# A change to a kernel

A Trainium2 kernel in Tile. Each change is traced through the code before it is run; then its result is given, and at the end why.

## The inputs

From the reference program:

~~~python
D_MODEL = 1024
BATCH = 1
SEQ = 512
DEPTH = 1
HEAD_DIM = 64
N_META = 16
BLOCK = 128
NEG_INF = -1e30
SWA_WINDOW = 128
SWA_Q_HEADS = 8
SWA_KV_HEADS = 2
SWA_GROUP = SWA_Q_HEADS // SWA_KV_HEADS
FOX_HEADS = 8
LRU_WIDTH = D_MODEL // 2
LRU_BLOCKS = 8
LRU_BLOCK_DIM = LRU_WIDTH // LRU_BLOCKS
CONV_WIDTH = 4
LRU_C = 8.0
REL_BUCKETS = 32
REL_MAX_DIST = 128
D_FF = ((-(-8 * D_MODEL // 3)) + 255) // 256 * 256
N_BRANCH = 3
SPLIT_SIZES = (
    SWA_Q_HEADS * HEAD_DIM,
    SWA_KV_HEADS * HEAD_DIM,
    SWA_KV_HEADS * HEAD_DIM,
    FOX_HEADS * HEAD_DIM,
    FOX_HEADS * HEAD_DIM,
    FOX_HEADS * HEAD_DIM,
    FOX_HEADS,
    LRU_WIDTH,
    LRU_WIDTH,
    N_BRANCH * D_MODEL,
)
IN_COLS = sum(SPLIT_SIZES)
M_HEADS = 4
M_HEAD_DIM = 128
M_WIDTH = M_HEADS * M_HEAD_DIM
CHUNK = 64
D_HEADS = 4
D_HEAD_DIM = 64
D_V_DIM = 2 * D_HEAD_DIM
D_WIDTH = D_HEADS * D_V_DIM
ROPE_THETA = 500000.0
ROPE_DIM = D_HEAD_DIM // 4
Q_BLOCK = 128
N_GROUPS = 4
TOP_K = 2
EPS = 1e-6
def setup_inputs(seed=0):
    out = dict(first_inputs(seed))
    for name, value in second_inputs(seed + 1).items():
        if name != "x":
            out[name + "_2"] = value
    return out
def setup_inputs(seed=0):
    import zlib
    import numpy as np
    out = dict(_drawn_inputs(seed))
    spreads = {}
    factors = {'norm_mix': 3.549,
     'swa_sinks': 64.0,
     'lru_b_r': 8.0,
     'lru_b_i': 8.0,
     'norm1_w_2': 4.739,
     'b_igate_2': 193.353,
     'conv_b_2': 52.608,
     'mlstm_norm_w_2': 18.208,
     'q_norm_w_2': 7.626,
     'k_norm_w_2': 8.0,
     'lam_q1_2': 50.616,
     'lam_k1_2': 50.544,
     'lam_q2_2': 8.0,
     'lam_k2_2': 6.194,
     'subln_w_2': 16.701,
     'b_rg_2': 20.962,
     'b_re_2': 26.088,
     'norm2_w_2': 4.766}
    for name, (base, spread) in spreads.items():
        noise = np.random.default_rng([zlib.crc32(name.encode()), seed]).standard_normal(out[name].shape)
        drawn = base * np.exp(spread * noise) if base else spread * noise
        out[name] = __import__('jax').numpy.asarray(drawn.astype(out[name].dtype))
    for name, factor in factors.items():
        out[name] = (out[name] * factor).astype(out[name].dtype)
    return out
~~~

## The kernel

This version passes the check below. Parts that the changes do not touch are left out, as marked.

~~~python
import math
from collections import deque
from contextlib import ExitStack
import numpy as np
import concourse.bass as bass
import concourse.tile as tile
from concourse import mybir
from concourse._compat import with_exitstack
FT = mybir.dt.float32
FR = mybir.dt.float32r
I32 = mybir.dt.int32
AF = mybir.ActivationFunctionType
OP = mybir.AluOpType
AX = mybir.AxisListType
ET = mybir.EngineType
D = 1024
# ... lines 17 to 20 left out
NE = 32
# ... lines 22 to 30 left out
DIFF = (4, 2, 4, 4)
NQ = NE // 4
NX = 16
# ... lines 34 to 40 stand in the diff
    k = w.shape[0] // 128
    return w[:, cols].reshape(k, 128, len(cols)).transpose(1, 0, 2)
def _unit(w, cols, kts=None):
    a = _ka(w, list(cols))
    return a if kts is None else a[:, kts]
# ... lines 46 to 51 left out
C2 = dict(qm=0, km=512, vm=1024, om=1536, i=2048, f=2052, qd=2056, kd=2568, vd=3080, gm=3592, gd=4616)
# ... lines 53 to 55 left out
def _plan():
    plan = []
    def add(name, units, n, f):
        plan.append((name, units, n, f))
    def pair(name, key, cols0, cols1, k=8):
        add(name, 2, k * 128, lambda I: np.stack([_unit(I[key], cols0), _unit(I[key], cols1)], 1))
# ... lines 62 to 114 left out
    def bmat(name, key, c0):
        for c in range(2):
            add(name, 2, 1024, lambda I, c=c: np.stack(
                [_unit(I[key], _r(c0, 512), slice(4 * c, 4 * c + 2)),
                 _unit(I[key], _r(c0, 512), slice(4 * c + 2, 4 * c + 4))], 1))
# ... lines 120 to 126 left out
    for key in ("vm", "om"):
        for h in range(2):
            c = C2[key] + 256 * h
            pair(key, "w_in_2", _r(c, 128), _r(c + 128, 128))
    def gates2(key):
        for j in range(4):
            c = C2[key] + 256 * j
            pair("g2", "w_in_2", _r(c, 128), _r(c + 128, 128))
    def branch2(key):
        for j in range(2):
            add("br2", 2, 1024, lambda I, j=j, key=key: np.stack(
                [_unit(I[key], _r(512 * j, 256)), _unit(I[key], _r(512 * j + 256, 256))], 1))
# ... lines 139 to 144 left out
    for q in range(NQ):
        four = EXPERTS[4 * q:4 * q + 4]
        for k in range(8):
            add("gu", 1, 2048, lambda I, four=four, r=slice(128 * k, 128 * k + 128): np.concatenate(
                [I[key][e][r] for e in four for key in ("w_gate_2", "w_up_2")], 1))
# ... lines 150 to 153 left out
    return plan
# ... lines 155 to 164 left out
LATE = slice(COFF["mnw"][0], COFF["mnw"][0] + D)
# ... lines 166 to 173 left out
def _layout(inp):
    I = {}
    for k, v in inp.items():
        a = np.asarray(v)
        I[k] = a[0] if (a.ndim > 1 and a.shape[0] == 1) else a
    plan = _plan()
    ws = np.zeros((len(plan), 128, 2048), np.float32)
    for n, (name, units, fl, f) in enumerate(plan):
# ... lines 182 to 215 left out
    seq = I["rel_bias_table"][_bucket(dist)].transpose(0, 2, 1).copy()
    seq[np.broadcast_to(((dist < 0) | (dist >= 128))[:, None], seq.shape)] = -BIG
    bd = np.zeros((128, 2, 4, 128), np.float32)
    for j, key in enumerate(("lru_w_r", "lru_w_i")):
        for b in range(8):
            r = 64 * (b % 2)
            bd[r:r + 64, j, b // 2, r:r + 64] = I[key][b]
# ... lines 223 to 226 left out
class Bg:
    def __init__(self):
        self.q = deque()
    def add(self, gen):
        self.q.append(gen)
        return gen
    def tick(self, n=1):
        for _ in range(n):
            while self.q:
                try:
                    next(self.q[0])
                    break
                except StopIteration:
                    self.q.popleft()
    def finish(self, gen=None):
        while self.q and (gen is None or gen in self.q):
            self.tick()
class Later:
    def __init__(self):
        self.active = []
    def add(self, gen):
        self.active.append(gen)
        self.step(gen)
        return gen
# ... lines 251 to 255 left out
    def tick(self):
        for g in list(self.active):
            self.step(g)
    def finish(self, gen=None):
        while self.active and (gen is None or gen in self.active):
            self.tick()
def pipe(items, depth, every=1):
# ... lines 263 to 265 left out
    while items or active:
# ... lines 267 to 271 left out
        if items and len(active) < depth and n % every == 0:
            g = items.pop(0)
            try:
                next(g)
                active.append(g)
# ... lines 277 to 281 left out
def tile_kernel(ctx: ExitStack, tc: tile.TileContext, ws, ada, c_d, hT_d, cst_d, seq_d, bd_d, wr_d, pos_d, out):
    nc = tc.nc
    V, S, G, PE = nc.vector, nc.scalar, nc.gpsimd, nc.tensor
    cpool = ctx.enter_context(tc.tile_pool(name="cpool", bufs=1))
# ... lines 286 to 289 left out
    mpool = ctx.enter_context(tc.tile_pool(name="mpool", bufs=2))
    dpool = ctx.enter_context(tc.tile_pool(name="dpool", bufs=1, space=bass.MemoryType.DRAM))
    psum = ctx.enter_context(tc.tile_pool(name="psum", bufs=1, space=bass.MemoryType.PSUM))
    mctx = ctx.enter_context(ExitStack())
    mctx.enter_context(tc.manual_schedule())
    bank = [psum.tile([128, 512], FT, name=f"bank{i}") for i in range(8)]
    B = lambda shape, dt=FT, name="b": bpool.tile(shape, dt, name=name, tag="B")
    SM = lambda shape, dt=FT, name="s": spool.tile(shape, dt, name=name, tag="S")
    TN = lambda shape, dt=FT, name="t": tpool.tile(shape, dt, name=name, tag="T")
    ST = lambda shape, dt=FT, name="st": tpool.tile(shape, dt, name=name, tag="ST", bufs=4)
# ... lines 300 to 308 left out
    def C(name, a=0, b=None):
        o, w = COFF[name]
        return cst[:, o + a:o + (w if b is None else b)]
    jp = SM([128, 128], I32, name="jp")
    G.iota(jp, pattern=[[1, 128]], base=0, channel_multiplier=-1)
    ident = cpool.tile([128, 128], FT, name="ident")
    V.tensor_scalar(ident, jp, 0.0, None, op0=OP.is_equal)
# ... lines 316 to 320 left out
    plan = _plan()
    units = []
    for n, (name, nu, fl, _) in enumerate(plan):
        if name not in ("gu", "dn"):
            for j in range(nu):
                units.append((n, j, fl, name))
    class Stream:
        WR, PARTS = 3, 3
        def __init__(self, order):
            self.order = order
# ... lines 331 to 341 stand in the diff
        def load(self):
            key = kind, n = self.order[self.lp]
            t = self.slots.popleft()
            if kind == "a":
                self.queue.dma_start(t, ada[n])
            else:
                _, nu, fl, _ = plan[n]
                self.queue.dma_start(t[:, :nu * fl], ws[n][:, :nu * fl])
            self.raw[key] = t
            self.lp += 1
        def first(self):
            t = self.slots.popleft()
            self.raw[self.order[0]] = t
# ... lines 355 to 362 left out
            for j in range(2):
                self.done[j] = self.used[j] = self.parts.popleft()
                parts.append(self.done[j])
            self.sp = 2
            for n, (j, c) in enumerate(hs):
# ... lines 368 to 370 left out
                S.copy(h[:, c], v[:, j, c])
                V.tensor_sub(l[:, c], v[:, j, c], h[:, c].bitcast(FT))
            self.free(self.order[0])
        def need(self, key):
            while key not in self.raw:
                self.load()
        def fill(self):
# ... lines 378 to 384 stand in the diff
            t = self.raw["w", n][:, j * fl:(j + 1) * fl]
            h, l = self.used[self.sp] = self.parts.popleft()
            S.copy(h[:, :fl], t)
            eng.tensor_sub(l[:, :fl], t, h[:, :fl].bitcast(FT))
            self.done[self.sp] = (h[:, :fl], l[:, :fl])
            self.sp += 1
            if self.sp == len(units) or units[self.sp][0] != n:
                self.free(("w", n))
        def next(self):
# ... lines 394 to 397 left out
            return self.done.pop(u)
        def ahead(self):
            self.fill()
            while self.parts and self.sp < len(units):
                self.split()
            self.fill()
        def lend(self, parts):
            n = len(self.parts)
            self.more(0, parts)
            self.lent = list(self.parts)[n:]
        def release(self, u, keep=0):
            t = self.used.pop(u)
            if any(t is x for x in self.lent):
                if len(self.lent) > keep:
                    self.lent = [x for x in self.lent if x is not t]
                    return
            self.parts.append(t)
        def end(self):
            for u in sorted(self.used):
                if u < self.up:
                    self.parts.append(self.used.pop(u))
    bg = Bg()
    n_ada = 24
    n_wo = [name for name, *_ in plan].index("wo")
# ... lines 422 to 431 stand in the diff
    def ada_chunk(n):
        st.need(("a", n))
        raw = st.raw["a", n].rearrange("p (j k) -> p j k", j=2)
        for j in range(2):
            V.tensor_tensor_reduce(raw[:, j], raw[:, j], c_all, 1.0, 0.0, op0=OP.mult, op1=OP.add,
                                   accum_out=mod[:, 2 * n + j:2 * n + j + 1])
        st.free(("a", n))
# ... lines 439 to 443 left out
    def unit(k, ahead=True):
        wh, wl = st.next()
        if ahead:
            st.ahead()
        return wh.rearrange("p (k c) -> p k c", k=k), wl.rearrange("p (k c) -> p k c", k=k)
    def after():
        st.end()
        n = units[st.up - 1][0]
        if units[st.up][0] != n and n in ada_at:
            ada_chunk(ada_at[n])
    later = Later()
    def slack(n):
        for _ in range(n):
            yield
    def tick():
        later.tick()
        bg.tick()
    def mm3(outs, wh, wl, rh, rl, nk, first=True, last=True, mid=True):
        for k in range(nk):
            for ps, sl in outs:
                PE.matmul(ps, lhsT=wh(k), rhs=rh(k, sl), start=first and k == 0, stop=False)
            for ps, sl in outs:
                PE.matmul(ps, lhsT=wh(k), rhs=rl(k, sl), start=False, stop=False)
            for ps, sl in outs:
                PE.matmul(ps, lhsT=wl(k), rhs=rh(k, sl), start=False, stop=last and k == nk - 1)
            if mid and k % 2 == 1 and k < nk - 1:
                tick()
# ... lines 471 to 473 left out
    def unitA(ah, al, outs_of, k=8):
# ... lines 475 to 477 left out
        tick()
        after()
        return [o[0] for o in outs]
    def pairA(ah, al, prep=lambda k: None, fin=lambda k: None, ts=ALL):
        us = [unit(8, False) for _ in range(2)]
        ps = [DB() for _ in range(2)]
        prep(0)
        for k in range(8):
# ... lines 486 to 488 left out
            for (wh, wl), p in zip(us, ps):
# ... lines 490 to 492 left out
            if k == 6:
                st.ahead()
        after()
        return ps
    def matB(ah, al, evac, prep=None, fin=None):
# ... lines 498 to 501 left out
        for c in range(4):
            wh, wl = unit(2, not prep)
            if prep:
# ... lines 505 to 508 left out
                st.ahead()
            for i in range(4):
# ... lines 511 to 516 left out
                tick()
# ... lines 518 to 521 left out
        for _ in rsqrt_steps(out_t, ms, tmp):
# ... lines 523 to 525 left out
        V.tensor_scalar(a.bitcast(I32), ms.bitcast(I32), 1, None, op0=OP.logical_shift_right)
        V.tensor_scalar(out_t.bitcast(I32), a.bitcast(I32), -1.0, 1597463007.0, op0=OP.mult, op1=OP.add)
        for _ in range(3):
# ... lines 529 to 532 left out
    def split(hi, lo, src, scale=None):
        if scale is None:
            S.copy(hi, src)
            V.tensor_sub(lo, src, hi.bitcast(FT))
        else:
            S.mul(hi, src, scale)
            V.scalar_tensor_tensor(lo, src, scale, hi.bitcast(FT), op0=OP.mult, op1=OP.subtract)
# ... lines 540 to 543 left out
    def sum_rows(pb, c0, parts, n=4, off=0, first=True, last=True):
        for j, a in enumerate(parts):
            for i in range(n):
                PE.matmul(pb[:, c0 + i:c0 + i + 1], lhsT=a[:, off + 128 * i:off + 128 * i + 128], rhs=ones,
                          start=first and i == j == 0, stop=last and j == len(parts) - 1 and i == n - 1)
    def log1p_exp_neg_abs(out_t, x, tmp):
        e, z, z2 = tmp
        S.activation(e, x, AF.Abs)
        S.activation(e, e, AF.Exp, scale=-1.0)
        V.tensor_scalar(z, e, 2.0, None, op0=OP.add)
# ... lines 554 to 559 left out
        V.tensor_scalar(out_t, out_t, 2.0, 2.0, op0=OP.mult, op1=OP.add)
        V.tensor_mul(out_t, out_t, z)
    def log_sigmoid(out_t, x, tmp):
        S.activation(tmp, x, AF.Abs)
        S.activation(tmp, tmp, AF.Exp, scale=-1.0)
        S.activation(tmp, tmp, AF.Ln, bias=1.0)
        V.scalar_tensor_tensor(out_t, x, 0.0, tmp, op0=OP.min, op1=OP.subtract)
# ... lines 567 to 572 left out
    XS = slice(NM, T)
# ... lines 574 to 579 left out
    halves = st.first()
    for k in range(0, 8, 2):
        nc.sync.dma_start(hT[k // 4][:, k % 4:k % 4 + 2], hT_d[:, k:k + 2])
        if k < 6:
            next(halves)
# ... lines 585 to 588 left out
    def v_prep(k):
        if k == 3:
            for _ in halves:
# ... lines 592 to 601 left out
    first = pairA(v_h, v_l, v_prep, v_fin, XS)
# ... lines 603 to 605 left out
    V.tensor_scalar(r5[0][:, :5], bank[4][:, :5], 1.0 / D, EPS, op0=OP.mult, op1=OP.add)
    rsqrt(r5[1][:, :5], r5[0][:, :5], (r5[2][:, :5], r5[3][:, :5]))
    first += unitA(v_h, v_l, one_bank)
# ... lines 609 to 611 left out
    S.copy(rb[:, NM:], bank[5])
    S.copy(rb[:, :NM], bank[6][:, :NM])
# ... lines 614 to 616 left out
    for t in range(3):
        qa_out(t, first[t])
    ut = {}
    def u_tiles():
        for k in range(9):
            if k < 8:
                t = ut[k] = SM([128, T], name="ut")
                V.scalar_tensor_tensor(t, X(hT, k), C("nm", k, k + 1), rb, op0=OP.mult, op1=OP.mult)
                S.copy(X(uh, k), t)
            yield
            if k:
                V.tensor_sub(X(ul, k - 1), ut.pop(k - 1), X(uh, k - 1).bitcast(FT))
    ug = later.add(u_tiles())
# ... lines 630 to 640 left out
    vm = mpool.tile([16, 128], FT, name="vm", tag="vm", bufs=1)
    def to_natural(p, dst_x, dst_m, r=None):
        t = SM([128, T], name="vt")
        for h in range(2):
            S.copy(t[:, HALF[h]], p[h])
# ... lines 646 to 652 left out
        if r is None:
            S.copy(dst_x, qv)
# ... lines 655 to 658 left out
    later.add(to_natural(unitA(v_h, v_l, two_banks), vx, vm, r5[1]))
    later.finish(ug)
    oa_h = B([128, 4, 512], FR, name="oah")
    oa_l = B([128, 4, 512], FR, name="oal")
    def swa_item(t, i):
        ps, pt, po = [bank[4], bank[5]], [bank[4][:, 256:], bank[5][:, 256:]], bank[6 + t % 2]
        w = 144 if i == 0 else 256
        k0 = 0 if i == 0 else NM + 128 * (i - 1)
        for a in range(2):
            r = slice(64 * a, 64 * a + 64)
            PE.matmul(ps[a][:, :w], lhsT=qa[r, t, 128 * i:128 * i + 128], rhs=ka[r, k0:k0 + w],
# ... lines 670 to 674 left out
        for a in range(2):
            h = t + 4 * a
            V.tensor_tensor_reduce(s[:, a, :w], ps[a][:, :w], nbias[:, h, 256 - w:], 1.0,
# ... lines 678 to 680 left out
        for a in range(2):
            S.activation(s[:, a, :w], s[:, a, :w], AF.Exp, bias=nm[:, a:a + 1], scale=-1.0, accum_out=rs[:, a:a + 1])
# ... lines 683 to 700 left out
        for a, copy in ((0, S.copy), (1, V.tensor_copy)):
            if i == 0:
                copy(pT[:NM, a, 0], ptv[a][:NM, 0])
                copy(pT[:, a, 1], ptv[a][:, 1])
            else:
                copy(pT[:, a], ptv[a])
        yield
        yield from slack(SWA[1])
        for b in range(2):
            for a in range(2):
                r = slice(64 * a, 64 * a + 64)
                if b == 0:
                    vv, pp = (vm[:, r], pT[:NM, a, 0]) if i == 0 else (vx[:, i - 1, r], pT[:, a, 0])
# ... lines 714 to 725 left out
    vfm = mpool.tile([16, 512], FT, name="vfm", tag="vfm", bufs=1)
    for t in range(4):
        S.mul(qf[:, t], uX(), -0.125)
    for t in range(4):
        p = uT()
        for h in range(2):
            S.copy(kf[:, t, HALF[h]], p[h])
# ... lines 733 to 742 left out
    V.tensor_tensor_scan(cum, l2, lf, 0.0, op0=OP.mult, op1=OP.add)
# ... lines 744 to 746 left out
    def load_cum(p):
        for a in range(2):
            h = 2 * p + a
            ncb[h] = SM([128, T], name="ncb")
            G.dma_start(ncb[h], bass.AP(tensor=cum_d.tensor, offset=cum_d.offset + h * T, ap=[[0, 128], [1, T]]))
    load_cum(0)
    for t in range(4):
        later.add(to_natural(uT(), vfx[:, :, 128 * t:128 * t + 128], vfm[:, 128 * t:128 * t + 128]))
    later.finish()
    bg.finish(swa)
    of_h = B([128, 4, 512], FR, name="ofh")
    of_l = B([128, 4, 512], FR, name="ofl")
    def fox_item(p, i):
        ps, pt, pm, po = [bank[2], bank[3]], [bank[4], bank[5]], bank[6], bank[7]
# ... lines 761 to 765 left out
        for a in range(2):
            r = slice(64 * a, 64 * a + 64)
            q = qf[r, p, off:off + 128]
            PE.matmul(ps[a][:, :nx], lhsT=q, rhs=kf[r, p, NM:NM + nx], start=True, stop=True)
        PE.matmul(pm[:, :32], lhsT=qf[:, p, off:off + 128], rhs=kfm[:, p], start=True, stop=True)
        cbm = mpool.tile([128, 2, 128], FT, name="cbm", tag="cbm")
# ... lines 772 to 776 left out
        for a in range(2):
# ... lines 778 to 781 left out
            if i:
                V.tensor_tensor_reduce(s[a][:, NM:dg], ps[a][:, :off], nb[:, NM:dg], 1.0, m0,
                                       op0=OP.add, op1=OP.min, accum_out=sm[:, 10 + a:11 + a])
                m0 = sm[:, 10 + a:11 + a]
            V.tensor_tensor_reduce(s[a][:, dg:dg + 128], ps[a][:, off:nx], cbm[:, a], 1.0, m0,
                                   op0=OP.add, op1=OP.min, accum_out=sm[:, a:a + 1])
        yield
        for a in range(2):
            S.activation(s[a][:, :dg + 128], s[a][:, :dg + 128], AF.Exp, bias=sm[:, a:a + 1], scale=-1.0,
# ... lines 791 to 803 left out
        pM = mpool.tile([16, 256], FT, name="fxpm", tag="fxpm")
# ... lines 805 to 828 left out
    def branch_units(g, oh, ol, acc_to, done=None):
# ... lines 830 to 907 left out
        V.tensor_scalar(w, w, 0.044715, 1.0, op0=OP.mult, op1=OP.add)
        V.tensor_mul(w, w, y)
        yield
        S.activation(w, w, AF.Tanh, scale=math.sqrt(2.0 / math.pi))
        yield
        V.scalar_tensor_tensor(dst, w, 1.0, y, op0=OP.add, op1=OP.mult)
# ... lines 914 to 947 left out
    G.dma_start(c_all, bass.AP(tensor=c_d.tensor, offset=c_d.offset, ap=[[0, 128], [1, D]]))
# ... lines 949 to 952 left out
    def squares(src, t, parts, scale=1.0):
        sq = SM([128, 512], name="sq")
        S.activation(sq, src, AF.Square, scale=scale)
# ... lines 956 to 996 left out
        S.activation(w, y, AF.Tanh, scale=0.5)
        V.scalar_tensor_tensor(w, w, 1.0, y, op0=OP.add, op1=OP.mult)
# ... lines 999 to 1088 left out
    V.tensor_scalar(kk, kk, 12582912.0, None, op0=OP.subtract)
# ... lines 1090 to 1175 left out
    def qk_evac(dst, wname, col):
# ... lines 1177 to 1202 left out
        def f(i, p):
# ... lines 1204 to 1207 left out
            if i == 3:
                later.add(all_out())
# ... lines 1210 to 1213 left out
    for b in range(2):
        for c in range(4):
            if not b:
                us.append((st.up, *unit(2)))
            wh, wl = us[c][1:]
            for i in (2 * b, 2 * b + 1):
# ... lines 1220 to 1229 left out
                tick()
                if c == 3:
                    evac(i, qd[i])
            if b:
                st.release(us[c][0])
                st.ahead()
# ... lines 1236 to 1238 left out
        for _ in second_half:
            pass
    later.add(x1_tiles())
    matB(z_h, z_l, qk_evac(kT, "kn", C("kc")))
    matB(z_h, z_l, lambda i, p: S.copy(vd[:, i], p))
    later.finish()
# ... lines 1245 to 1247 left out
    held = set()
# ... lines 1249 to 1258 left out
        V.tensor_scalar(ok, m[0], lmax, None, op0=OP.is_lt)
# ... lines 1260 to 1266 left out
        for _ in range(OUT_SLACK):
# ... lines 1268 to 1278 left out
    def diff_item(h, i):
        ps, pt, po = [bank[2], bank[3]], bank[4], bank[5 + i % 2]
        n = 128 * (i + 1)
        off = 128 * i
        for a in range(2):
            r = slice(64 * a, 64 * a + 64)
            PE.matmul(ps[a][:, :n], lhsT=qT[r, h, off:off + 128], rhs=kT[r, h, :n], start=True, stop=True)
# ... lines 1286 to 1288 left out
        for a in range(2):
            V.tensor_tensor_reduce(s[a][:, :n], ps[a][:, :n], mbig[:, 384 - off:512], 1.0, 3.0e38,
                                   op0=OP.add, op1=OP.min, accum_out=sm[:, a:a + 1])
        yield
        for a in range(2):
            S.activation(s[a][:, :n], s[a][:, :n], AF.Exp, bias=sm[:, a:a + 1], scale=-1.0, accum_out=sm[:, 2 + a:3 + a])
# ... lines 1295 to 1305 left out
        aT = SM([128, 512], name="dfa")
        S.copy(aT[:, :n], pt[:, :n])
        yield
        yield from slack(DIFF[1])
        for b in range(i + 1):
            PE.matmul(po[:, 128 * h:128 * h + 128], lhsT=aT[:, 128 * b:128 * b + 128],
                      rhs=vd[:, b, 128 * h:128 * h + 128], start=b == 0, stop=b == i)
        if h == 3:
            later.add(diff_out(i, po))
# ... lines 1315 to 1319 left out
    def conv_silu(p, c, dst):
        cw = lambda i: C("cw2", 4 * c + i, 4 * c + i + 1)
        y = SM([128, 512], name="cy")
        S.activation(y, p, AF.Identity, bias=C("cb2", c, c + 1), scale=cw(3))
        if c < 4:
            xp = SM([128, 512], name="cx")
            S.copy(xp, p)
# ... lines 1327 to 1343 left out
        S.activation(w, y, AF.Tanh, scale=0.5)
        yield
        yield
        V.scalar_tensor_tensor(dst, w, 1.0, y, op0=OP.add, op1=OP.mult)
    for h in range(4):
        later.add(conv_silu(zX(), h, qm[:, h]))
        later.add(conv_silu(zX(), 4 + h, km[:, h]))
# ... lines 1351 to 1355 left out
    def mlstm_gates(p):
# ... lines 1357 to 1361 left out
        S.activation(ftmp, ftmp, AF.Exp, scale=-1.0)
        S.activation(ftmp, ftmp, AF.Ln, bias=1.0)
        yield
        yield
        V.scalar_tensor_tensor(fg, Fc, 0.0, ftmp, op0=OP.min, op1=OP.subtract)
        V.memset(ftmp, 1.0)
        yield
        V.tensor_tensor_scan(Fc, ftmp, fg, 0.0, op0=OP.mult, op1=OP.add)
# ... lines 1370 to 1372 left out
        V.tensor_tensor_scan(fg, ftmp, ig, 0.0, op0=OP.mult, op1=OP.max)
# ... lines 1374 to 1380 left out
        S.activation(Fc, Fc, AF.Exp, scale=-1.0)
# ... lines 1382 to 1390 left out
    later.add(mlstm_gates(zX()))
    v1 = B([128, 4, 4, 129], name="v1")
    V.memset(v1[:, :, :, 128:129], 1.0)
    def v_natural(p, h):
        t = SM([128, 512], name="vt")
        S.copy(t, p)
# ... lines 1397 to 1403 left out
        S.copy(v1[:, :, h, :128], q.rearrange("p (i c) -> p i c", i=4))
    for h in range(4):
        later.add(v_natural(zX(), h))
    om = B([128, 4, 512], name="om")
    for h in range(4):
        S.activation(om[:, h], zX(), AF.Tanh, scale=0.5)
# ... lines 1410 to 1413 left out
    def mlstm_head(h):
        nM = SM([128, 512], name="nM")
        G.dma_start(nM, bass.AP(tensor=nm_d.tensor, offset=nm_d.offset + 512 * h, ap=[[0, 128], [1, 512]]))
        yield
        sT = []
        for j in range(4):
            n = 512 - 128 * j
            ps = bank[2 + j % 2]
            PE.matmul(ps[:, :n], lhsT=km[:, h, 128 * j:128 * j + 128], rhs=qm[:, h, 128 * j:], start=True, stop=True)
# ... lines 1423 to 1426 left out
            V.scalar_tensor_tensor(w[:, :n], ps[:, :n], MS, w[:, :n], op0=OP.mult, op1=OP.mult)
            G.affine_select(w[:, :128], w[:, :128], pattern=[[1, 128]], compare_op=OP.is_ge, fill=0.0, base=0,
                            channel_multiplier=-1)
            sT.append(w)
# ... lines 1431 to 1443 left out
        later.add(mlstm_out(h, pn))
# ... lines 1445 to 1463 left out
        V.reduce_sum(m[0], sq, axis=AX.X)
# ... lines 1465 to 1479 left out
    bg.finish(diff)
    later.finish()
# ... lines 1482 to 1484 left out
    bg.finish(mls)
    later.finish()
# ... lines 1487 to 1498 left out
    G.iota(ioi, pattern=[[1, 512]], base=0, channel_multiplier=0)
# ... lines 1500 to 1503 left out
    for i, (p, b) in enumerate((([[256, 8], [32, 4]], 0), ([[256, 8], [0, 4]], 256), ([[0, 8], [-32, 4]], 96),
# ... lines 1505 to 1518 left out
    h_d = dpool.tile([4, 128, D], FT, name="h_d")
    o_d = out[0].rearrange("(i p) c -> i p c", i=4)
    wr2 = SM([128, 8, 36], name="wr2")
    st.more(MORE0, 0)
    def x2_tile(t, p):
# ... lines 1524 to 1527 left out
        else:
            sums.append(SM([128, 512], name="sq"))
# ... lines 1530 to 1532 left out
            sum_rows(bank[7], 0, sums[:1], last=False)
# ... lines 1534 to 1537 left out
        if t == 7:
            sum_rows(bank[7], 0, sums[1:], first=False)
            r4.append(row_scale(bank[7]))
# ... lines 1541 to 1545 left out
        (S.copy if t % 2 else V.tensor_copy)(row, q)
# ... lines 1547 to 1551 left out
    def row_scale(pb):
        ms, y, a, b = small4()
        V.tensor_scalar(ms, pb[:, :4], 1.0 / D, EPS, op0=OP.mult, op1=OP.add)
# ... lines 1555 to 1558 left out
        V.scalar_tensor_tensor(y, b, 1.5, y, op0=OP.add, op1=OP.mult)
        return y
    gh, gh2 = (TN([128, 16], name="gh")[:, :8] for _ in range(2))
    for t in range(8):
# ... lines 1563 to 1565 left out
        st.end()
# ... lines 1567 to 1575 left out
            S.activation(gh2[:, :1], ones, AF.Sqrt)
        later.add(x2_tile(t, p))
    later.finish()
# ... lines 1579 to 1584 stand in the diff
        h = TN([128, 16], FR, name="two")[:, :x.shape[1]]
        G.tensor_copy(h, x)
        G.tensor_copy(dst[:, :, 0], h.bitcast(FT))
# ... lines 1588 to 1590 left out
    o, _ = COFF["mnw"]
    gate = [cst[:, o + 512 * k:o + 512 * k + 512] for k in range(2)]
    for k in range(2):
        for j in range(4):
            PE.matmul(bank[2 + k][:, 128 * j:128 * j + 128],
                      lhsT=gh[:, 4 * k + j:4 * k + j + 1].to_broadcast([128, 128]), rhs=ident, start=True, stop=True)
        S.copy(gate[k], bank[2 + k])
# ... lines 1598 to 1606 stand in the diff
        if used[0] + n > 528 or not sc:
            sc.append(SM([128, 528], name="rs"))
            used[0] = 0
# ... lines 1610 to 1614 left out
        elif len(dims) == 3:
            r = r.rearrange("p (a b c) -> p a b c", a=dims[0], b=dims[1])
        return r
    def last(x, n):
# ... lines 1619 to 1624 left out
    def first_max(x, n, j, oh=None):
        mx, d, s = R(4), R(4, n), R(4, n)
        V.reduce_max(mx, x, axis=AX.X)
        V.tensor_sub(d, x, last(mx, n))
        V.scalar_tensor_tensor(s, d, 0.0, iom[:, None, :n].to_broadcast([128, 4, n]), op0=OP.is_ge, op1=OP.mult)
        V.tensor_reduce(j, s, axis=AX.X, op=OP.min)
        if oh is not None:
            V.tensor_tensor(oh, iom[:, None, :n].to_broadcast([128, 4, n]), last(j, n), op=OP.is_equal)
        return mx, d
    lg, gi, goh, oh1 = R(4, 36), R(4), R(4, 4), R(4, 8)
    V.tensor_mul(lg, pl, last(r4, 36))
    V.tensor_add(lg, lg, C("brt")[:, None, :].to_broadcast([128, 4, 36]))
    _, gd = first_max(lg[:, :, 0:4], 4, gi, goh)
# ... lines 1638 to 1642 left out
    V.reduce_sum(es, tmp, axis=AX.X)
    m1, _ = first_max(es, 8, js[:, 0], oh1)
    V.scalar_tensor_tensor(es2, oh1, -3.0e38, es, op0=OP.mult, op1=OP.add)
    m2, _ = first_max(es2, 8, js[:, 1])
    ex, wk = R(4), R(8)
    V.scalar_tensor_tensor(ek, js, 4.0, gi[:, None, :].to_broadcast([128, 2, 4]), op0=OP.mult, op1=OP.add)
# ... lines 1649 to 1655 stand in the diff
        PE.matmul(pt, lhsT=every, rhs=cnt_h[:, i], start=i == 0, stop=i == 3)
    for ps in (before, placed):
        PE.matmul(ps, lhsT=upper, rhs=cnt_h, start=True, stop=False)
# ... lines 1659 to 1665 stand in the diff
    tot, more, since, dist = R(32), R(33), R(32), R(32)
    V.memset(more[:, :1], 0.0)
    V.tensor_scalar(more[:, 1:], pt, -16.0, 1.0 - 2.0 ** -10, op0=OP.add, op1=OP.mult)
    V.tensor_scalar(more[:, 1:], more[:, 1:], LOTS, LOTS, op0=OP.add, op1=OP.subtract)
    V.tensor_tensor_scan(since, more[:, :32], inner_e, 0.0, op0=OP.add, op1=OP.mult)
    V.tensor_add(dist, since, more_e)
    place, far = R(4, 32), R(4, 32)
    V.scalar_tensor_tensor(far, before, 32.0, over(dist), op0=OP.is_ge, op1=OP.mult)
    V.tensor_add(place, far, placed)
    def slot_of(place):
        prod, slot = R(2, 4, 32), R(2, 4)
        V.tensor_mul(prod, oh, place[:, None].to_broadcast([128, 2, 4, 32]))
        V.reduce_sum(slot, prod, axis=AX.X)
        return slot
    slot, end, past = slot_of(place), R(2, 4), R(2, 4)
    V.tensor_scalar(end, js, 1001.0, 256.0, op0=OP.add, op1=OP.mult)
    V.tensor_tensor(past, slot, end, op=OP.is_ge)
    V.scalar_tensor_tensor(slot, past, 8192.0, slot, op0=OP.mult, op1=OP.add)
    def slots_of(slot):
        slot = slot.rearrange("p a b -> p (a b)")
        sa, sb, tf = R(8), R(8), R(8, 16)
        V.tensor_scalar(sa, slot, 1.0 / 128, -127.0 / 256, op0=OP.mult, op1=OP.add)
        V.tensor_scalar(sa, sa, MAGIC, MAGIC, op0=OP.add, op1=OP.subtract)
# ... lines 1689 to 1700 left out
    def by_slot(ps, ohb, tk):
        for n in range(8):
            PE.matmul(ps, lhsT=ohb[n // 4][:, n % 4], rhs=tk(n), start=n == 0, stop=n == 7)
    def values(w, ps):
        V.reduce_sum(w, ps.rearrange("p (v a) -> p a v", v=2), axis=AX.X)
# ... lines 1706 to 1710 left out
    inv = bank[2][:, :16]
    by_slot(inv, ohb, lambda n: tk[:, n, 0])
    keep_busy(2)
    hidx = cpool.tile([128, 16], I32, name="hidx")
    r4s, w_s = (cpool.tile([128, 16], FT, name=n) for n in ("r4s", "w_s"))
    V.tensor_scalar(hidx, inv, float(NONE), None, op0=OP.add)
# ... lines 1717 to 1730 stand in the diff
    tkn = SM([128, 8, 2, 16], FR, name="tk")
    spread_a(V, tkn, tf, tok[:, :, 1:3])
    inv2 = bank[3][:, :32]
    by_slot(inv2, ohb, lambda n: tkn[:, n].rearrange("p v a -> p (v a)"))
    values(r4s, inv2)
    lot, lot_f, lot_i = R(8, 4, 4), R(32), cpool.tile([128, 32], I32, name="lot")
    upto = R(32)
    V.tensor_add(upto, since, more[:, 1:])
    V.tensor_scalar(io9, io[:, :32], 32.0, None, op0=OP.mult)
    V.tensor_tensor(lot, io9[:, None, :4, None].to_broadcast([128, 8, 4, 4]),
                    upto.rearrange("p (q j) -> p q j", j=4)[:, :, None, :].to_broadcast([128, 8, 4, 4]), op=OP.is_ge)
    V.reduce_sum(lot_f, lot.rearrange("p q t j -> p (q t) j"), axis=AX.X)
    V.tensor_scalar(lot_i, lot_f, 3.0, 512.0, op0=OP.min, op1=OP.mult)
# ... lines 1744 to 1750 stand in the diff
        V.reciprocal(pg, pg)
        V.tensor_scalar(m1, ex, 1.0, None, op0=OP.add)
        V.reciprocal(m1, m1)
        V.tensor_mul(wk[:, :4], pg, m1)
        V.tensor_mul(wk[:, 4:], wk[:, :4], ex)
# ... lines 1756 to 1762 stand in the diff
        return nc.values_load(ap, engines=engines, min_val=0, max_val=hi,
                              skip_runtime_bounds_check_because="clamped on the chip")
# ... lines 1765 to 1770 stand in the diff
        V.memset(one32, 1.0)
        V.tensor_scalar(lim, since, -1.0, 128.0, op0=OP.mult, op1=OP.add)
        V.tensor_scalar(lim, lim, 0.0, 32.0, op0=OP.max, op1=OP.add)
        V.tensor_sub(left, tot, lim)
        V.tensor_scalar(left, left, 0.0, None, op0=OP.max)
        V.tensor_scalar(n_p, left, 127.0 / 2, 1.0 / 128, op0=OP.add, op1=OP.mult)
        V.tensor_scalar(n_p, n_p, MAGIC, MAGIC, op0=OP.add, op1=OP.subtract)
        yield
        V.tensor_tensor_scan(to_p, one32, n_p, 0.0, op0=OP.mult, op1=OP.add)
# ... lines 1780 to 1782 left out
        V.tensor_tensor(far, rank, over(lim), op=OP.is_lt)
        V.scalar_tensor_tensor(place, far, 8192.0, rank, op0=OP.mult, op1=OP.add)
        V.scalar_tensor_tensor(left, from_p, 128.0, lim, op0=OP.mult, op1=OP.subtract)
        V.tensor_add(place, place, over(left))
# ... lines 1787 to 1791 left out
        tks = []
        for k in range(2):
            t = SM([128, 4, 5, 16], FR, name="tk5")
# ... lines 1795 to 1801 stand in the diff
        values(w_s2, inv[:, 48:])
        yield
        here, past, w_e = R(NX, 32), R(NX, 32), R(32)
# ... lines 1805 to 1810 left out
        for dst, x, a, b in ((ex_w, next_e, 12.0 / 256, n_dense - 12.0), (ex_j, more_e, -16.0, 1536.0)):
            V.tensor_scalar(w_e, x, a, b, op0=OP.mult, op1=OP.add)
            V.tensor_mul(past, here, w_e[:, None].to_broadcast([128, NX, 32]))
# ... lines 1814 to 1822 stand in the diff
                          start=True, stop=True)
            for t in range(4):
                n, s = 4 * h + t, p[:, 128 * t:128 * t + 128]
                if t % 2:
                    V.tensor_scalar(x[:, n], s, a1[:, 8 + n:9 + n], MOD(3, n), op0=OP.mult, op1=OP.add)
                else:
                    S.activation(x[:, n], s, AF.Identity, bias=MOD(3, n), scale=a1[:, 8 + n:9 + n])
    def act(p):
        a = mpool.tile([128, 256], FT, name="ea", tag="cbm")
        S.activation(a, p[:, :256], AF.Tanh, scale=0.5)
# ... lines 1833 to 1862 stand in the diff
            c = slice(32 * j, 32 * j + 32)
# ... lines 1864 to 1920 stand in the diff
    mctx.close()
    n_any = vload(any_i[0:1, 0:1], 1)
    with tc.For_i(0, n_any, 1) as _:
        n_x = vload(nx_i[0:1, 0:1], NX)
        with tc.For_i(0, n_x, 1) as i:
            raws = list(st.slots)[:3]
            vw = vload(ex_w[0:1, bass.ds(i, 1)], len(plan) - 12, [ET.SP])
            vj = vload(ex_j[0:1, bass.ds(i, 1)], 1536, [ET.SP])
            for c in range(3):
                for k in range(4):
                    nc.sync.dma_start(raws[c][:, 512 * k:512 * k + 512],
                                      ws[bass.ds(vw + (4 * c + k), 1), :, bass.ds(vj, 512)].rearrange("o p c -> p (o c)"))
            idx, sw = TN([128, 16], I32, name="idx")[:, :1], TN([128, 16], name="sw")[:, :2]
# ... lines 1934 to 1946 stand in the diff
                    PE.matmul(bank[2 + h], lhsT=aT[:, k], rhs=raws[2][:, 512 * n:512 * n + 512], start=k == 0, stop=k == 1)
                V.scalar_tensor_tensor(y[:, 512 * h:512 * h + 512], bank[2 + h], sw[:, 1:], gate[h], op0=OP.mult, op1=OP.mult)
            scatter(y, idx)
_INS = ["ws", "ada", "c", "hT", "cst", "seq", "bd", "wr", "pos"]
_OUTS = [((1, SEQ, D), "float32")]
def kernel(**inputs):
# ... lines 1953 to 1959 left out
    for name in _INS:
        a = laid[name]
        arrays[f"in_{name}_dram"] = a
        args.append(nc.dram_tensor(f"in_{name}_dram", a.shape, _mybir.dt.from_np(a.dtype), kind="ExternalInput").ap())
    for i, (shape, dtype) in enumerate(_OUTS):
        dt = _mybir.dt.from_np(np.dtype(dtype))
        args.append(nc.dram_tensor(f"out_{i}_dram", shape, dt, kind="ExternalOutput").ap())
# ... lines 1967 to 1970 left out
~~~

## The check

Each version is built for the chip and then run in the instruction-level simulator with its race detector on. The run must end, and the outputs must be finite and agree with the reference within bounds. A version can fail by a data race, a semaphore race, a deadlock, NaN or inf, wrong values, a read of memory that it has not written, or a refusal by the build. The simulator fills memory that was never written with NaN and refuses most reads of bytes that still belong to an earlier tile. Tile gives a tile its slot at its first write; tiles of one tag take their slots in the order in which the code first writes them, while other ready work may be reordered; a deadlock over slots is found when the kernel is built.

## Change 1, to the kernel above

~~~diff
--- before.py
+++ after.py
@@ -34,7 +34,7 @@
 NONE = 1024
 MAGIC = 12582912.0
 LOTS = 32 * MAGIC
-MORE0 = 7
+MORE0, EARLY = 7, 3
 Z1 = (1, 0, 0, 1, 2, 2, 2)
 Z2 = ((1, 1, 1, 1, 1, 0, 0, 0), (0, 0, 1, 0, 0, 2, 2, 2))
 def _ka(w, cols):
@@ -331,11 +331,14 @@
             self.lp = self.sp = self.up = 0
             self.hold, self.queue = False, nc.sync
             self.raw, self.done, self.used = {}, {}, {}
+            self.early, self.left = [], 0
             self.slots = deque(wpool.tile([128, 2048], FT, name=f"wr{i}") for i in range(self.WR))
             parts = [wpool.tile([128, 2, 1024], FR, name="wp", tag="P", bufs=self.PARTS) for _ in range(self.PARTS)]
             self.parts = deque([t[:, 0], t[:, 1]] for t in parts)
         def more(self, slots, parts):
-            self.slots.extend(B([128, 2048], name="wb") for _ in range(slots))
+            new = [B([128, 2048], name="wb") for _ in range(slots)]
+            self.slots.extend(new)
+            self.early.extend(new)
             for _ in range(parts):
                 t = B([128, 2, 1024], FR, name="wp")
                 self.parts.append([t[:, 0], t[:, 1]])
@@ -378,7 +381,12 @@
             while self.lp < len(self.order) and self.slots and not self.hold:
                 self.load()
         def free(self, key):
-            self.slots.append(self.raw.pop(key))
+            t = self.raw.pop(key)
+            if self.left and any(t is x for x in self.early):
+                self.left -= 1
+                self.early = [x for x in self.early if x is not t]
+            else:
+                self.slots.append(t)
         def split(self, eng=V):
             n, j, fl, name = units[self.sp]
             self.need(("w", n))
@@ -422,10 +430,18 @@
     ada_at = {n_wo + n: n for n in range(n_ada)}
     order = []
     n_dense = [name for name, *_ in plan].index("gu")
-    for n in range(len(plan)):
+    for n in range(n_dense):
         order.append(("w", n))
         if n - 2 in ada_at:
             order.append(("a", ada_at[n - 2]))
+    fours = [(q, n_dense + 12 * q) for q in range(NQ)]
+    jobs = []
+    for q, n in fours:
+        jobs += [(q, n + k) for k in range(8)]
+        if q:
+            jobs += [(q - 1, n - 4 + k) for k in range(4)]
+    jobs += [(NQ - 1, n + 8 + k) for k in range(4)]
+    order += [("w", n) for _, n in jobs]
     st = Stream(order)
     c_all = cst[:, LATE]
     mod = cpool.tile([128, 48], FT, name="mod")
@@ -1579,6 +1595,7 @@
     r4, = r4
     del mh, ml, x2
     st.slots.extend(wpool.tile([128, 2048], FT, name="wq", tag="P", bufs=st.PARTS) for _ in range(st.PARTS))
+    st.more(EARLY, 0)
     st.fill()
     st.hold = True
     def in_two(dst, x):
@@ -1598,9 +1615,12 @@
     def keep_busy(n):
         for _ in range(n):
             PE.matmul(bank[1], lhsT=ident, rhs=io, start=True, stop=True)
-    gb = [B([128, 2, D], name="gb") for _ in range(2)]
-    for g in gb:
-        G.memset(g, 0.0)
+    gb, xT, yo = [], [], []
+    def rows_place():
+        gb.append(B([128, 2, D], name="gb"))
+        G.memset(gb[-1], 0.0)
+        xT.append(B([128, 2, 8, 128], name="xT"))
+    rows_place()
     sc, used = [], [0]
     def R(*dims):
         n = math.prod(dims)
@@ -1649,7 +1669,7 @@
     V.tensor_tensor(oh, io9[:, None, None, :].to_broadcast([128, 2, 4, 32]),
                     ek[:, :, :, None].to_broadcast([128, 2, 4, 32]), op=OP.is_equal)
     V.tensor_add(cnt_h, oh[:, 0], oh[:, 1])
-    keep_busy(2)
+    keep_busy(9)
     pt, before, placed = bank[0][:, :32], *(bank[0][:, 32 + 128 * j:160 + 128 * j].rearrange("p (i e) -> p i e", i=4)
                                             for j in range(2))
     for i in range(4):
@@ -1659,7 +1679,7 @@
         for i in (3, 2, 1):
             PE.matmul(ps[:, 4 - i:], lhsT=every, rhs=cnt_h[:, :i], start=False, stop=i == 1 and ps is before)
     PE.matmul(placed, lhsT=every, rhs=first_4, start=False, stop=True)
-    keep_busy(5)
+    keep_busy(8)
     V.tensor_sub(ex, m2, m1)
     def over(x):
         return x[:, None].to_broadcast([128, 4, 32])
@@ -1717,14 +1737,11 @@
     def gather(dst, idx):
         G.indirect_dma_start(out=dst, out_offset=None, in_=h_d.rearrange("i p c -> (i p) c"),
                              in_offset=bass.IndirectOffsetOnAxis(ap=idx, axis=0), bounds_check=SEQ - 1, oob_is_err=False)
-    xT = [B([128, 2, 8, 128], name="xT") for _ in range(2)]
     wd = [B([128, 4, 512], name="wd") for _ in range(2)]
-    yo = B([128, 2, D], name="yo")
     def rows_in(q):
         for r in range(2):
             gather(gb[q % 2][:, r], hidx[:, 2 * q + r:2 * q + r + 1])
     rows_in(0)
-    rows_in(1)
     st.hold, st.queue = False, G
     st.fill()
     st.queue = nc.sync
@@ -1744,7 +1761,7 @@
     rank = R(4, 32)
     V.tensor_copy(rank, before)
     V.tensor_copy(tot, pt)
-    keep_busy(6)
+    keep_busy(2)
     def slot_weights():
         S.activation(ex, ex, AF.Exp)
         V.reduce_sum(pg, gx, axis=AX.X)
@@ -1756,7 +1773,8 @@
         in_two(tok[:, :, 3:], wk)
         tkw = SM([128, 8, 2, 16], FR, name="tk")
         spread_a(G, tkw, tf, tok[:, :, 3:])
-        inv3 = bank[3][:, 32:64]
+        yield
+        inv3 = bank[7][:, :32]
         by_slot(inv3, ohb, lambda n: tkw[:, n].rearrange("p v a -> p (v a)"))
         values(w_s, inv3)
     def vload(ap, hi, engines=None):
@@ -1765,6 +1783,7 @@
     nx_i, any_i = (cpool.tile([128, 1], I32, name=n) for n in ("nx_i", "any_i"))
     ex_w, ex_j, hidx2 = (cpool.tile([128, NX], I32, name=n) for n in ("ex_w", "ex_j", "hidx2"))
     r4s2, w_s2 = (cpool.tile([128, NX], FT, name=n) for n in ("r4s2", "w_s2"))
+    aside = [None]
     def crowded():
         lim, left, n_p, to_p, from_p = (R(32) for _ in range(5))
         one32 = R(32)
@@ -1795,7 +1814,7 @@
             spread_a(V, t, tf, tok, slice(4 * k, 4 * k + 4))
             tks.append(t)
         yield
-        inv = bank[4][:, :80]
+        inv = aside[0][:, :80]
         by_slot(inv, ohb, lambda n: tks[n // 4][:, n % 4].rearrange("p v a -> p (v a)"))
         V.tensor_scalar(hidx2, inv[:, :16], float(NONE), None, op0=OP.add)
         values(r4s2, inv[:, 16:48])
@@ -1814,9 +1833,11 @@
             V.reduce_sum(res, past, axis=AX.X)
             V.tensor_copy(dst, res)
             yield
-    def turned(x, g, scale, banks, tag="vm"):
+    def norm_of(scale, tag):
         d = mpool.tile([128, 128], FT, name="dg", tag=tag, bufs=1)
         V.tensor_scalar(d, ident, scale, None, op0=OP.mult)
+        return d
+    def turned(x, g, d, banks):
         for h, p in enumerate(banks):
             for t in range(4):
                 PE.matmul(p[:, 128 * t:128 * t + 128], lhsT=g[:, 512 * h + 128 * t:512 * h + 128 * t + 128], rhs=d,
@@ -1833,30 +1854,30 @@
         V.scalar_tensor_tensor(a, a, 1.0, p[:, :256], op0=OP.add, op1=OP.mult)
         V.tensor_mul(a, a, p[:, 256:])
         return a
-    def act_T(a, p):
+    def act_T(a, p, aT=None):
         for k in range(2):
             PE.transpose(p[:, 128 * k:128 * k + 128], a[:, 128 * k:128 * k + 128], ident)
-        aT = mpool.tile([128, 2, 128], FT, name="aT", tag="fxpm")
+        if aT is None:
+            aT = mpool.tile([128, 2, 128], FT, name="aT", tag="fxpm")
         S.copy(aT, p[:, :256].rearrange("p (k s) -> p k s", k=2))
         return aT
     def scatter(y, idx):
         return G.indirect_dma_start(out=out[0], out_offset=bass.IndirectOffsetOnAxis(ap=idx, axis=0), in_=y,
                                     in_offset=None, bounds_check=SEQ - 1, oob_is_err=False, compute_op=OP.add)
-    def turn(q, r):
-        turned(xT[q % 2][:, r], gb[q % 2][:, r], r4s[:, 2 * q + r:2 * q + r + 1], bank[4:6] if r else bank[6:8],
-               "vfm" if r else "vm")
-        if r and q + 2 < NQ:
-            rows_in(q + 2)
+    def turn(q, r, banks):
+        turned(xT[q % 2][:, r], gb[q % 2][:, r], norm_of(r4s[:, 2 * q + r:2 * q + r + 1], "vfm" if r else "vm"), banks)
     def lot_regs(q):
         return [vload(lot_i[0:1, 4 * q + j:4 * q + j + 1], 1536, [ET.DVE if j < 2 else ET.Activation]) for j in range(4)]
-    dealt = [0]
-    def deal(n, regs):
+    regs, dealt = {}, {}
+    def deal(i):
+        q, n = jobs[i]
+        if n == n_dense + 12 * q:
+            regs[q] = lot_regs(q)
         st.need(("w", n))
         w = st.raw["w", n]
-        t = wd[dealt[0] % 2]
-        dealt[0] += 1
+        t = wd[i % 2]
         for j in range(4):
-            (V.tensor_copy if j < 2 else S.copy)(t[:, j], w[:, bass.ds(regs[j], 512)])
+            (V.tensor_copy if j < 2 else S.copy)(t[:, j], w[:, bass.ds(regs[q][j], 512)])
         return w, t
     def product(ps, x, w, first, last):
         for j in range(4):
@@ -1864,57 +1885,81 @@
             PE.matmul(ps[c], lhsT=x(c), rhs=w(j), start=first, stop=last)
     def own(w):
         return lambda j: w[:, 512 * j:512 * j + 512]
-    def done(n):
-        st.free(("w", n))
-        st.fill()
-    st.fill()
-    scatters = []
-    regs = lot_regs(0)
-    first = [deal(n_dense + k, regs) for k in range(2)]
-    turn(0, 0)
-    for q in range(NQ):
-        n0 = n_dense + 12 * q
-        x = xT[q % 2]
-        for k in range(8):
-            w, t = first.pop(0) if first else deal(n0 + k, regs)
-            for r in range(2):
-                if q == k == 0 and r == 1:
-                    turn(0, 1)
-                product(bank[r], lambda c: x[:, r, k, c], (lambda j: t[:, j]) if r else own(w), k == 0, k == 7)
-            if q == k == 0:
-                slot_weights()
-                later.add(crowded())
-            done(n0 + k)
-        a = [act(bank[r]) for r in range(2)]
-        if q + 1 < NQ:
-            for r in range(2):
-                turn(q + 1, r)
-        aT = [act_T(a[r], bank[6 + r]) for r in range(2)]
-        def halves(h):
-            for r in range(2):
-                V.scalar_tensor_tensor(yo[:, r, 512 * h:512 * h + 512], bank[2 + 2 * h + r], w_s[:, 2 * q + r:2 * q + r + 1],
-                                       gate[h], op0=OP.mult, op1=OP.mult)
-        for h in range(2):
-            for k in range(2):
-                n = n0 + 8 + 2 * h + k
-                w, t = deal(n, regs)
-                for r in range(2):
-                    product(bank[2 + 2 * h + r], lambda c: aT[r][:, k, c], (lambda j: t[:, j]) if r else own(w), k == 0, k == 1)
-                done(n)
-                if h and not k:
-                    halves(0)
-        halves(1)
-        if q + 1 < NQ:
-            regs = lot_regs(q + 1)
-        before_q = scatters[-1:]
-        scatters = [scatter(yo[:, r], hidx[:, 2 * q + r:2 * q + r + 1]) for r in range(2)]
+    def halves(q, h):
+        for r in range(2):
+            V.scalar_tensor_tensor(yo[0][:, r, 512 * h:512 * h + 512], bank[4 + 2 * h + r], w_s[:, 2 * q + r:2 * q + r + 1],
+                                   gate[h], op0=OP.mult, op1=OP.mult)
+    def add_rows(q):
+        last = scatters[-1:]
+        scatters[:] = [scatter(yo[0][:, r], hidx[:, 2 * q + r:2 * q + r + 1]) for r in range(2)]
         if q == NQ - 1:
             tc.declare_no_dep(scatters[1].ins, scatters[0].ins, reason="no row of out in both")
-            tc.add_manual_dep(scatters[1].ins, before_q[0].ins.name,
+            tc.add_manual_dep(scatters[1].ins, last[0].ins.name,
                               mybir.DependencyInfo(mybir.DependencyClass.Sync, mybir.DependencyReason.DATA),
                               reason="rows of out added to before")
-        later.tick()
-        later.tick()
+    a, aT, scatters = {}, {}, []
+    def acts(q):
+        a[q] = [act(bank[2 * (q % 2) + r]) for r in range(2)]
+    def acts_T(q):
+        p = bank[2 * (q % 2)]
+        aT[q] = [act_T(x, p[:, 256 * r:256 * r + 256], SM([128, 2, 128], name="aT") if q == NQ - 1 else None)
+                 for r, x in enumerate(a.pop(q))]
+    def beside(q, k):
+        other = bank[2 - 2 * (q % 2):4 - 2 * (q % 2)]
+        aside[0] = other[1]
+        if q and k == 0:
+            acts(q - 1)
+        elif q and k == 2:
+            acts_T(q - 1)
+        elif k in (4, 6) and q + 1 < NQ:
+            turn(q + 1, k // 2 - 2, other)
+            if k == 6 and q + 2 < NQ:
+                rows_in(q + 2)
+        if q == 0 and k == 2:
+            rows_place()
+            rows_in(1)
+            yo.append(B([128, 2, D], name="yo"))
+            later.add(slot_weights())
+        elif q == 1 and k == 3:
+            later.finish()
+            later.add(crowded())
+        elif q > 1 and k in (5, 7):
+            later.tick()
+    st.fill()
+    st.left = EARLY
+    turn0 = [norm_of(r4s[:, r:r + 1], "vfm" if r else "vm") for r in range(2)]
+    dealt[0] = deal(0)
+    turned(xT[0][:, 0], gb[0][:, 0], turn0[0], bank[2:4])
+    for i, (q, n) in enumerate(jobs):
+        if i + 1 < len(jobs):
+            dealt[i + 1] = deal(i + 1)
+        w, t = dealt.pop(i)
+        k = n - n_dense - 12 * q
+        for r in range(2):
+            if i == 0 and r == 1:
+                turned(xT[0][:, 1], gb[0][:, 1], turn0[1], bank[4:6])
+            if k < 8:
+                ps, x = bank[2 * (q % 2) + r], lambda c: xT[q % 2][:, r, k, c]
+                first, last = k == 0, k == 7
+            else:
+                ps, x = bank[4 + 2 * (k // 10) + r], lambda c: aT[q][r][:, k % 2, c]
+                first, last = k % 2 == 0, k % 2 == 1
+            product(ps, x, (lambda j: t[:, j]) if r else own(w), first, last)
+        st.free(("w", n))
+        w = t = None
+        st.fill()
+        if k < 8:
+            beside(q, k)
+        elif k == 10:
+            halves(q, 0)
+        elif k == 11:
+            halves(q, 1)
+            add_rows(q)
+            aT.pop(q)
+        if q == NQ - 2 and k == 8:
+            acts(NQ - 1)
+        elif q == NQ - 2 and k == 10:
+            acts_T(NQ - 1)
     later.finish()
     mctx.close()
     later.finish()
@@ -1934,13 +1979,13 @@
             V.tensor_copy(idx, hidx2[:, bass.ds(i, 1)])
             V.tensor_copy(sw[:, :1], r4s2[:, bass.ds(i, 1)])
             V.tensor_copy(sw[:, 1:], w_s2[:, bass.ds(i, 1)])
-            g, x, y = gb[0][:, 0], xT[0][:, 0], yo[:, 1]
+            g, x, y = gb[0][:, 0], xT[0][:, 0], yo[0][:, 1]
             gather(g, idx)
-            turned(x, g, sw[:, :1], bank[6:8])
+            turned(x, g, norm_of(sw[:, :1], "vm"), bank[6:8])
             for k in range(8):
                 PE.matmul(bank[0], lhsT=x[:, k], rhs=raws[k // 4][:, 512 * (k % 4):512 * (k % 4) + 512], start=k == 0, stop=k == 7)
             aT = act_T(act(bank[0]), bank[1])
-            V.memset(yo[:, 0, :1], 0.0)
+            V.memset(yo[0][:, 0, :1], 0.0)
             for h in range(2):
                 for k in range(2):
                     n = 2 * h + k
~~~

### Trace

1. The diff in order.
   - `EARLY` is 3. `Stream` gains `early` and `left`. `more` records its new slot tiles, and `free` retires up to `left` of them.
   - `order` is rebuilt through `jobs`: gate/up of group q, then down of q-1.
   - `st.more(EARLY, 0)` adds three B tiles. `gb`, `xT` and `yo` become lists, and the second buffers are made later.
   - `keep_busy` counts change (bank 1).
   - `slot_weights` becomes a generator using `bank[7][:, :32]`; `crowded` uses `aside[0]`.
   - `turned` takes a ready diagonal from `norm_of` (tags "vm", "vfm"). `act_T` may take a given tile.
   - `deal(i)` keeps registers per group. The main loop runs over `jobs`: accumulators in banks 0-3, down products in banks 4-7.
   - The dynamic loop uses `yo[0]` and `norm_of`.

2. Stream order. With b = n_dense: q=0 gives b..b+7. q=1 gives b+12..b+19, then `n - 4 + k` = b+8..b+11, the down tiles of group 0. For the last group n = b+84: gate/up b+84..b+91, down of group 6 at b+80..b+83, then `n + 8 + k` = b+92..b+95. All 96 tiles appear once, each group's gate/up before its down. `deal` asks in the same order as `order`, so `need` never skips. The ada chunks come from `range(n_dense)`; the plan entries between "wo" and "gu" are partly left out, so whether all 24 fall below `n_dense` cannot be counted here.

3. Do B slots suffice? Live B tiles named in this tail before: 7 wb, 2 gb, 2 xT, 2 wd, 1 yo = 14. After: 10 wb, 1 gb, 1 xT, 2 wd = 14, then three retired wb against gb1, xT1 and yo. The peak is unchanged if the retirements come in time. A slot is taken at first write: gb1 at job 2 (memset), xT1 at job 4 (`turn(1, 0)`), yo at the first `halves(0, 0)`, job 18. So one retirement is needed by job 2, two by job 4, three by job 18. The seven wb were appended before the last dense weights and receive the stream's next tiles, so early jobs falling in them is likely; the exact deque order rests on left-out lines. `w = t = None` before `st.fill()` drops the handles, and the retired tile's readers are all earlier in program order.

4. Can gb1's memset block GpSimd in a cycle? It waits for a job 0-2 weight tile. Those jobs need gb0's gathers, issued earlier on GpSimd by `rows_in(0)`. No path runs back to the memset.

5. Are gather and turn buffers reused safely? At q=0, k=6, `rows_in(2)` writes gb[0], read by the two `turned` calls at jobs 0. At q=5, `rows_in(7)` writes gb[1], whose group-5 rows were turned during q=4. xT[(q+1)%2] is rewritten at k=4 and 6 of q, after gate/up of q-1 was issued. Those are tracked tile dependencies.

6. Banks. Group 0 accumulates in banks 0,1 and group 1 in 2,3. At q=1, k=0 `acts(0)` reads 0,1; at k=2 `acts_T(0)` puts two 256-column halves in bank 0; at k=4,6 `turn(2, ...)` uses 0,1; group 2 then starts there with `first` true. For the last: `acts(7)` at down-6 k=8 and `acts_T(7)` at k=10 use 2,3, after gate/up 7 ended. Down: 8,9 give bank 4+r, 10,11 give bank 6+r; `halves` reads each pair after its second product. The Trainium skill's warning on `first_mm` clearing a bank's bits would bite only with two open groups in one bank and quadrant. Products at `ps[c]` use distinct 32-row quadrants, and the turns and by-slot sums run in the other pair, so none overlaps.

7. The bank-7 sum. `slot_weights` stops at its `yield` at q=0, k=2 and finishes by `later.finish()` at q=1, k=3. The first down product into bank 7 is job 18. `w_s` is thus written before `halves(0, 0)` reads it.

8. `aside[0]`. `crowded` takes `inv` and consumes it without a yield in between, at k=5 or 7 of q>1, when `other[1]` holds only a finished turn or nothing. Group 7's aside is bank 1, where only finished data lies.

9. Small tiles. aT (tag "fxpm", two slots) of q is made at gate/up q+1, k=2, after down q-1. For q=7 it overlaps down 6, but `SM` supplies those tiles. "cbm" holds two activations from k=0 to 2. `turn0` keeps its handles while "vm" is requested again; does a held handle block a slot? The passing code already rebuilt `a` and `aT` while the old lists were bound over two slots each, so it does not.

10. `wd[i % 2]`: `deal(i+1)` writes the buffer last read by job i-1. `regs[q]` lasts until down q while `regs[q+1]` is loaded: at most four live values per engine.

11. Name shadowing. The loop assigns `first, last = k == 0, k == 7` in `tile_kernel`'s own scope, where `def last(x, n)` lives. Any helper called afterwards that uses `last(...)` would call a bool. Late callers are `slot_weights` and `crowded`. The printed `slot_weights` lines, `values`, `by_slot`, `slot_of` and `over` do not use it; printed 4-D broadcasts are spelled out by hand. `spread_a`, part of `slots_of` and some `crowded` lines are left out, so this stays open. The `last` in `add_rows` is local.

12. Tail. `raws = list(st.slots)[:3]`: 3 wr + 10 wb + 3 wq - 3 retired leaves 13 free. `yo[0]`, `gb[0]` and `xT[0]` are all written before the dynamic loop reads them; `norm_of(sw[:, :1], "vm")` writes its diagonal first.

13. Weighing: no printed line gives a race, stale read or wrong index. The riskiest new access is gb1's first write in a retired weight slot, which Tile holds back until the retired tile's last use. The residual risks are `last` being rebound and slot order in left-out lines. The forecast is a pass, with a build refusal the next likeliest.

Verdict before the run: it passes the check (chance of passing: 63 in 100).

### Result

The version passed the check. It also gave the right result on a Trainium2 chip.

## Why change 1 passed

A near version deadlocked:

~~~text
DeadlockException: Deadlock detected!
Tile aT_11478 (needed by I-11479, InstTensorCopy from kernel.py::1861) is waiting for a slot of tag 'fxpm' of pool 'mpool' (bufs=2); all of that tag's slots are held by aT_11364, aT_11368.
If the tiles on a line above must be live at the same time, raise bufs= for their tag or give some of them another tag.
  line 2010, in kernel: with _tile.TileContext(nc) as tc:
~~~

From that version to this one:

~~~diff
--- before.py
+++ after.py
@@ -1855,8 +1855,9 @@
         V.tensor_mul(a, a, p[:, 256:])
         return a
-    def act_T(a, p):
+    def act_T(a, p, aT=None):
         for k in range(2):
             PE.transpose(p[:, 128 * k:128 * k + 128], a[:, 128 * k:128 * k + 128], ident)
-        aT = mpool.tile([128, 2, 128], FT, name="aT", tag="fxpm")
+        if aT is None:
+            aT = mpool.tile([128, 2, 128], FT, name="aT", tag="fxpm")
         S.copy(aT, p[:, :256].rearrange("p (k s) -> p k s", k=2))
         return aT
@@ -1902,5 +1903,6 @@
     def acts_T(q):
         p = bank[2 * (q % 2)]
-        aT[q] = [act_T(x, p[:, 256 * r:256 * r + 256]) for r, x in enumerate(a.pop(q))]
+        aT[q] = [act_T(x, p[:, 256 * r:256 * r + 256], SM([128, 2, 128], name="aT") if q == NQ - 1 else None)
+                 for r, x in enumerate(a.pop(q))]
     def beside(q, k):
         other = bank[2 - 2 * (q % 2):4 - 2 * (q % 2)]
~~~

The change is most fragile at the last two groups. Elsewhere `acts_T(q - 1)` runs at k=2 of gate/up q, after down q-2 has read its `aT`, so the two slots of "fxpm" suffice. For the last group, `elif q == NQ - 2 and k == 10:` calls `acts_T(NQ - 1)` while down 6 is unfinished: job k=11 still reads both `aT[6]` tiles, through `aT[q][r][:, k % 2, c]`. Four tiles are therefore live.

In the near version all four had tag "fxpm". The message shows `aT_11478`, needed by I-11479, waiting for a slot of `bufs=2` held by `aT_11364` and `aT_11368`. These holders are likely group 6's pair, since the message does not give their group. That program was never built.

Here `SM([128, 2, 128], name="aT") if q == NQ - 1 else None` puts group 7's pair in another pool, and `if aT is None:` skips the "fxpm" request. The deciding rule comes from the message: tiles that must be live together need enough slots of their tag, or another tag. The number of "S" slots is not printed; the build and the chip run show they were enough.

The trace in hindsight. The forecast was right. Step 9 decided it: "For q=7 it overlaps down 6, but `SM` supplies those tiles", exactly what the near version lacked.

Step 6 is false in "the turns and by-slot sums run in the other pair": at i=0 the second turn uses `bank[4:6]`, and `inv3` is in `bank[7]`, which step 7 handles. Step 9 is false for group 7 in "from k=0 to 2": there `acts` and `acts_T` run at k=8 and k=10 of down 6. Neither alters the outcome.

Steps 2, 3 and 11 rested on left-out lines: ada placement, deque order, and `last` rebound to a bool. The pass settles that none broke this run, as it does step 9's held `turn0` handles.

To carry over. When a software-pipelined loop makes the next group's tiles earlier, in particular at the last group where the order differs, count the tiles of each tag still to be read at that trip against its `bufs`.
